# A change to a kernel

A Trainium2 kernel in Tile. Each change is traced through the code before it is run; then its result is given, and at the end why.

## The inputs

From the reference program:

~~~python
D_MODEL = 1024
BATCH = 1
SEQ = 2048
DEPTH = 1
D_MIX = 2 * D_MODEL
D_ATT = D_MIX // 2
ATT_HEAD_DIM = 64
ATT_HEADS = D_ATT // ATT_HEAD_DIM
ATT_STEPS = 128
DILATIONS = (1, 4, 16)
D_SSM = D_MIX - D_ATT
SSM_HEAD_DIM = 64
SSM_HEADS = D_SSM // SSM_HEAD_DIM
SSM_GROUPS = 2
SSM_STATE = 128
CONV_WIDTH = 4
CHUNK = 128
D_CONV = D_SSM + 2 * SSM_GROUPS * SSM_STATE
D_IN_PROJ = 4 * D_ATT + D_SSM + D_CONV + SSM_HEADS
SPLITS = (D_ATT, 2 * D_ATT, 3 * D_ATT, 4 * D_ATT, 4 * D_ATT + D_SSM, 4 * D_ATT + D_SSM + D_CONV)
NORM_EPS = 1e-5
kernel_name = 'hybrid_dilated_attn_ssd_block'
_drawn_inputs = setup_inputs
def setup_inputs(seed: int = 0) -> dict:
    key = jax.random.key(seed)
    ks = jax.random.split(key, 14)
    beta = (8.0 * DEPTH) ** -0.25
    f32 = jnp.float32
    x = jax.random.normal(ks[0], (BATCH, SEQ, D_MODEL), f32)
    col_scale = np.ones((D_IN_PROJ,), np.float32)
    col_scale[2 * D_ATT:3 * D_ATT] = beta
    col_scale[4 * D_ATT + D_SSM:4 * D_ATT + 2 * D_SSM] = beta
    w_in = jax.random.normal(ks[1], (DEPTH, D_MODEL, D_IN_PROJ), f32) * (D_MODEL ** -0.5) * jnp.asarray(col_scale)
    conv_w = jax.random.normal(ks[2], (DEPTH, CONV_WIDTH, D_CONV), f32) * (CONV_WIDTH ** -0.5)
    conv_b = 0.02 * jax.random.normal(ks[3], (DEPTH, D_CONV), f32)
    dt0 = jnp.exp(jax.random.uniform(ks[4], (DEPTH, SSM_HEADS), f32, math.log(1e-3), math.log(1e-1)))
    dt_bias = dt0 + jnp.log(-jnp.expm1(-dt0))
    a_log = jnp.log(jax.random.uniform(ks[5], (DEPTH, SSM_HEADS), f32, 1.0, 16.0))
    d_skip = 1.0 + 0.1 * jax.random.normal(ks[6], (DEPTH, SSM_HEADS), f32)
    att_norm_g = 1.0 + 0.1 * jax.random.normal(ks[7], (DEPTH, D_ATT), f32)
    ssm_norm_g = 1.0 + 0.1 * jax.random.normal(ks[8], (DEPTH, D_SSM), f32)
    w_out = jax.random.normal(ks[9], (DEPTH, D_MIX, D_MODEL), f32) * (D_MIX ** -0.5) * beta
    ln_g = 1.0 + 0.1 * jax.random.normal(ks[10], (DEPTH, D_MODEL), f32)
    ln_b = 0.02 * jax.random.normal(ks[11], (DEPTH, D_MODEL), f32)
    return {'x': x, 'w_in': w_in, 'conv_w': conv_w, 'conv_b': conv_b, 'dt_bias': dt_bias,
            'a_log': a_log, 'd_skip': d_skip, 'att_norm_g': att_norm_g, 'ssm_norm_g': ssm_norm_g,
            'w_out': w_out, 'ln_g': ln_g, 'ln_b': ln_b}
def setup_inputs(seed=0):
    import zlib
    import numpy as np
    out = dict(_drawn_inputs(seed))
    spreads = {}
    factors = {'conv_b': 3.806, 'ln_b': 2.849, 'd_skip': 2.683}
    for name, (base, spread) in spreads.items():
        noise = np.random.default_rng([zlib.crc32(name.encode()), seed]).standard_normal(out[name].shape)
        drawn = base * np.exp(spread * noise) if base else spread * noise
        out[name] = __import__('jax').numpy.asarray(drawn.astype(out[name].dtype))
    for name, factor in factors.items():
        out[name] = (out[name] * factor).astype(out[name].dtype)
    return out
~~~

## The kernel

This version passes the check below. Parts that the changes do not touch are left out, as marked.

~~~python
from contextlib import ExitStack
import numpy as np
import concourse.bass as bass
import concourse.tile as tile
from concourse import mybir
from concourse._compat import with_exitstack
F32 = mybir.dt.float32
F32R = mybir.dt.float32r
AF = mybir.ActivationFunctionType
OP = mybir.AluOpType
PSUM = bass.MemoryType.PSUM
DRAM = bass.MemoryType.DRAM
S = 2048
D = 1024
NR = 16
NJ = 128
BIG = 1.0e30
EPS = 1e-5
RR = [4 * (r % 4) + r // 4 for r in range(NR)]
OPTS = dict(schedule_with_timeline_sim=True)
ALPHA = float(np.float32(2.0 ** 0.25))
@with_exitstack
def hybrid_layer(ctx, tc, xT, xc, w52, wv, convw, convb, dtb, alog, dskp, gcol, wout,
                 lng, lnb, tabs, cst, out):
    nc = tc.nc
    def dap(t, off, ap):
        return bass.AP(tensor=t.tensor, offset=t.offset + off, ap=ap)
    ORDER = [*range(8, 16), *range(8)]
    consts = ctx.enter_context(tc.tile_pool(name="consts", bufs=1))
    dram = ctx.enter_context(tc.tile_pool(name="scr", bufs=1, space=DRAM))
    def dtile(name, shape):
        return dram.tile(shape, F32, name=name, tag=name)
# ... lines 33 to 36 left out
    d_wc = dtile("d_wc", [12, 7, 128, 1024])
    d_dt = dtile("d_dt", [128, 16, 16])
    d_xs = [dtile(f"d_xs{g}", [16, 128, 4, 128]) for g in range(2)]
    d_zs = [dtile(f"d_zs{g}", [16, 128, 2, 4, 64]) for g in range(2)]
# ... lines 41 to 50 left out
    ident = consts.tile([128, 128], F32, name="ident")
    one = consts.tile([128, 1], F32, name="one")
    nc.gpsimd.memset(one, 1.0)
    epst = consts.tile([128, 1], F32, name="epst")
    nc.gpsimd.memset(epst, EPS)
    gc = consts.tile([128, 16], F32, name="gc")
    def evac(i, o, a):
        if i % 2:
            nc.vector.tensor_copy(o, a)
        else:
            nc.scalar.copy(o, a)
    LEFT = ("B11", "T1", "B21", "T2", "B22", "T4", "T3")
    with ExitStack() as c1:
        sm = c1.enter_context(tc.tile_pool(name="sm", bufs=1))
        pp = c1.enter_context(tc.tile_pool(name="pp", bufs=5, space=PSUM))
        ss = c1.enter_context(tc.tile_pool(name="ss", bufs=3, space=PSUM))
        tri = sm.tile([128, 128], F32, name="tri")
        cw = sm.tile([128, 12, 4], F32, name="cw")
        cb = sm.tile([128, 12], F32, name="cb")
        dsk = sm.tile([128, 8], F32, name="dsk")
        tp = c1.enter_context(tc.tile_pool(name="tp", bufs=1, reuse_waits="tile"))
        def operand(nm):
            return [tp.tile([128, 4, 512], F32R, name=f"T{nm}{x}") for x in "hl"]
        def keep_T(nm, a):
            nc.sync.dma_start(d_T[0, nm][a].rearrange("p k t -> p (k t)"),
                              T0[nm][a].bitcast(F32).rearrange("p k t -> p (k t)"))
        vstage = ExitStack()
        ts = vstage.enter_context(tc.tile_pool(name="ts", bufs=1, reuse_waits="tile"))
        vp = vstage.enter_context(tc.tile_pool(name="vp", bufs=1, side="right", reuse_waits="tile"))
        T0 = {nm: operand(nm) for nm in ("B11", "B21", "B22")}
        B12 = [vp.tile([128, 4, 512], F32R, name=f"B12{x}") for x in "hl"]
        second = [operand(f"T{c}") for c in range(1, 5)]
        def x_op(k, i, a):
            if i:
                return second[k // 2][a][:, 2 * (k % 2):2 * (k % 2) + 2]
            left, right = (T0["B11"], B12) if k < 4 else (T0["B21"], T0["B22"])
            return left[a][:, k % 4], right[a][:, k % 4]
        COLS = ((0, 352), (352, 344), (696, 344))
        vw, vr, rows = {}, {}, {}
        def ask_v(pc, k):
            c0, w = COLS[pc]
            vr[k] = vp.tile([128, 352], F32, name="vraw", bufs=5)[:, 0:w]
            nc.gpsimd.dma_start(vr[k], wv[:, k, c0:c0 + w])
        def conv_v(pc, k):
            w, raw = COLS[pc][1], vr[k]
            vw[k] = vh, vl = [vp.tile([128, 352], F32R, name=f"v{p}{k}")[:, 0:w] for p in "hl"]
            nc.scalar.copy(vh, raw)
            nc.gpsimd.tensor_tensor(vl, raw, vh.bitcast(F32), op=OP.subtract)
        def ask_rows(key, src, cuts=1):
            rows[key] = st = ts.tile([128, 1024], F32, name="st", bufs=5)
            w = 1024 // cuts
            for c in range(cuts):
                nc.gpsimd.dma_start(st[:, w * c:w * c + w], src[:, w * c:w * c + w])
        def ask_x(k, i, cuts=1):
            ask_rows(("x", k, i), xT[k * 128:(k + 1) * 128, i * 1024:(i + 1) * 1024], cuts)
        def conv_x(k, i, cuts=1):
            st = rows["x", k, i].rearrange("p (a t) -> p a t", a=2)
            h, l = x_op(k, i, 0), x_op(k, i, 1)
            for c in range(2 if i == 0 or cuts == 2 else 1):
                s = slice(c, c + 1) if cuts == 2 else slice(0, 2)
                hc, lc, r = (h[c], l[c], st[:, c]) if i == 0 else (h[:, s], l[:, s], st[:, s])
                nc.scalar.copy(hc, r)
                nc.vector.tensor_tensor(lc, r, hc.bitcast(F32), op=OP.subtract)
        def v_mm(ps, pc, i, r, k):
            t = slice(r % 4 * NJ, r % 4 * NJ + NJ)
            if i:
                h, l = [x_op(k, i, a)[:, r // 4, t] for a in range(2)]
            else:
                h, l = [x_op(k, i, a)[r // 4][:, t] for a in range(2)]
            ps = ps[:, 0:COLS[pc][1]]
            nc.tensor.matmul(ps, h, vw[k][0], start=(k == 0), stop=False)
            nc.tensor.matmul(ps, h, vw[k][1], start=False, stop=False)
            nc.tensor.matmul(ps, l, vw[k][0], start=False, stop=(k == 7))
        dtj = vp.tile([128, 256], F32, name="dtj")
        def v_out(ps, pc, r):
            c0, w = COLS[pc]
            if pc == 2:
                w -= 16
                nc.vector.tensor_copy(dtj[:, 16 * r:16 * r + 16], ps[:, w:w + 16])
            vt = vp.tile([128, 352], F32, name="vt", bufs=6)[:, 0:w]
            evac(r, vt, ps[:, 0:w])
            nc.sync.dma_start(dap(d_v[0], 4 * r * D + c0, [[64 * D, 32], [D, 4], [1, w]]), vt)
        def keep_second(nm, j, a):
            t = second[j + (0 if nm == "B11" else 2)][a].rearrange("p (k f) t -> p k f t", f=2)
            nc.sync.dma_start(d_T[1, nm][a][:, 2 * j:2 * j + 2], t[:, :, int(nm == "B22")].bitcast(F32))
        def ask_sums(k):
            for h in range(2):
                kk = k + 4 * h
                ask_rows(("s", k, h), xT[kk * 128:(kk + 1) * 128, 0:1024])
        def sums_first(k, c):
            if k == 0 and c == 0:
                for n in range(1, 5):
                    T0[f"T{n}"] = operand(f"T{n}")
            r = [rows["s", k, h] for h in range(2)]
            b11, b12, b21, b22 = r[0][:, 0:512], r[0][:, 512:1024], r[1][:, 0:512], r[1][:, 512:1024]
            nm, o, a, b = (("T1", b11, b12, b11), ("T3", b12, b22, b12), ("T2", b22, b22, b11),
                           ("T4", b21, b22, b21))[c]
            h, l = [t[:, k] for t in T0[nm]]
            nc.vector.tensor_tensor(o, a, b, op=OP.subtract)
            nc.scalar.copy(h, o)
            nc.vector.tensor_tensor(l, o, h.bitcast(F32), op=OP.subtract)
        def sums_load(pool, p, k):
            r = [pool.tile([128, 1024], F32, name="st", bufs=2) for _ in range(2)]
            for h in range(2):
                kk = k + 4 * h
                nc.sync.dma_start(r[h], xT[kk * 128:(kk + 1) * 128, p * 1024:(p + 1) * 1024])
            return r
        def sums_part(pool, p, k, r, c):
            b11, b12, b21, b22 = r[0][:, 0:512], r[0][:, 512:1024], r[1][:, 0:512], r[1][:, 512:1024]
            nm, o, a, b = (("T1", b11, b12, b11), ("T3", b12, b22, b12), ("T2", b22, b22, b11),
                           ("T4", b21, b22, b21))[c]
            nc.vector.tensor_tensor(o, a, b, op=OP.subtract)
            t = pool.tile([128, 2, 512], F32R, name="to", bufs=2)
            nc.scalar.copy(t[:, 0], o)
            nc.vector.tensor_tensor(t[:, 1], o, t[:, 0].bitcast(F32), op=OP.subtract)
            nc.sync.dma_start(dap(d_T[p, nm], k * 512, [[2048, 128], [128 * 2048, 2], [1, 512]]), t.bitcast(F32))
        def split_w(e, hf, raw, t, store=True):
            g = gc[:, e:e + 1]
            nc.scalar.activation(t[:, 0], raw, AF.Copy, scale=g)
            nc.vector.scalar_tensor_tensor(t[:, 1], raw, g, t[:, 0].bitcast(F32), op0=OP.mult, op1=OP.subtract)
            put_w = lambda queue: queue.dma_start(d_wo[e][:, :, hf * 512:hf * 512 + 512], t.bitcast(F32))
            if store:
                put_w(nc.sync)
            else:
                after(2, lambda: put_w(nc.gpsimd))
        def split_row(e, hf):
            split_w(e, hf, rows["w", e][:, 512 * hf:512 * hf + 512],
                    ts.tile([128, 2, 512], F32R, name="to", bufs=3))
        plan = {}
        def at_step(n, f):
            plan.setdefault(n, []).append(f)
        order = [(i, pc, k) for i in (1, 0) for pc in range(3) for k in range(8)]
        for n, (i, pc, k) in enumerate(order):
            if n > 3:
                at_step(n - 4, lambda pc=pc, k=k: ask_v(pc, k))
                if n < 8:
                    at_step(n - 4, lambda k=k: ask_x(k, 1))
            if n > 1:
                at_step(n - 2, lambda pc=pc, k=k: conv_v(pc, k))
                if n < 8:
                    at_step(n - 2, lambda k=k: conv_x(k, 1))
        for k in range(8):
            at_step(8 + 2 * k, lambda k=k: ask_x(k, 0))
            at_step(10 + 2 * k, lambda k=k: conv_x(k, 0))
        for e in range(8):
            n = 9 + 4 * e
# ... lines 197 to 207 left out
        def first_loads():
            nc.sync.dma_start(ident, cst[:, 0:128])
            nc.sync.dma_start(tri, cst[:, 128:256])
            nc.sync.dma_start(cw, convw)
            nc.sync.dma_start(cb, convb)
            nc.sync.dma_start(dsk, dskp)
            nc.sync.dma_start(gc, gcol)
        at_step(2, first_loads)
        E = mybir.EngineType
        QUEUES = {E.PE, E.DVE, E.Activation, E.Pool}
        with tc.manual_schedule(engines=QUEUES):
            for k in range(4):
                ask_v(0, k)
                ask_x(k, 1, 2 if k == 0 else 1)
            for k in range(2):
                conv_v(0, k)
                conv_x(k, 1, 2 if k == 0 else 1)
            for n, (i, pc, k) in enumerate(order):
                if k == 0:
                    pst = [pp.tile([128, 512], F32, name="pp") for _ in range(5)]
                    pst += [ss.tile([128, 512], F32, name="ss") for _ in range(3)]
                for f in plan.pop(n, ()):
                    f()
                for r in range(8):
                    v_mm(pst[r], pc, i, r, k)
                if k == 7:
                    for r in range(8):
                        v_out(pst[r], pc, 8 * i + r)
            nc.sync.dma_start(d_dt.rearrange("j r h -> j (r h)"), dtj)
        vstage.close()
        wp = c1.enter_context(tc.tile_pool(name="wp", bufs=7, reuse_waits="tile"))
        wr = c1.enter_context(tc.tile_pool(name="wr", bufs=7, reuse_waits="tile"))
        ev = c1.enter_context(tc.tile_pool(name="ev", bufs=6, reuse_waits="tile"))
        def token_side(p):
            T = []
            def step(nm):
                def f():
                    T.append([tp.tile([128, 4, 512], F32R, name=f"T{nm}{x}") for x in "hl"])
                    for a, t in enumerate(T[-1]):
                        nc.gpsimd.dma_start(t.rearrange("p k t -> p (k t)"),
                                            d_T[p, nm][a].rearrange("p k t -> p (k t)"))
                return f
            return T, [step(nm) for nm in LEFT]
        def column_load(ct0, ct1, queue=nc.gpsimd, part=False):
            q = {}
            def load(nm, ct, h):
                q[nm] = wr.tile([128, 4, 128], F32, name="wr")
                queue.dma_start(q[nm], w52[ct][:, 4 * h:4 * h + 4, :])
            def first():
                q["S1"] = wr.tile([128, 4, 128], F32, name="wr")
                load("A11", ct0, 0)
            if part:
                return q, [lambda: load("A11", ct0, 0), lambda: load("A12", ct0, 1), lambda: load("A22", ct1, 1)]
            return q, [first, lambda: load("A12", ct0, 1), lambda: load("A22", ct1, 1), lambda: load("A21", ct1, 0)]
        SUMS = (1, 3, 4, 6)
        def column_side(q, save=None):
            W = []
            tt = lambda o, a, b, op=OP.subtract: nc.vector.tensor_tensor(q[o], q[a], q[b], op=op)
            def slot():
                W.append(wp.tile([128, 2, 4, 128], F32R, name="w"))
            def two(i, nm):
                t = W[i]
                nc.scalar.copy(t[:, 0], q[nm])
                nc.gpsimd.tensor_tensor(t[:, 1], q[nm], t[:, 0].bitcast(F32), op=OP.subtract)
                if save is not None and i in SUMS:
                    nc.sync.dma_start(d_wc[save, i], t.bitcast(F32).rearrange("p a k c -> p (a k c)"))
            def sums():
                tt("S1", "A21", "A22", OP.add)
                tt("A21", "A11", "A21")
            steps = [[], [slot, lambda: two(0, "A11")], [sums, slot, slot, lambda: two(2, "A12")],
                     [lambda: two(1, "S1")], [lambda: tt("A11", "S1", "A11")],
                     [lambda: tt("A12", "A12", "A11"), slot, lambda: two(3, "A11")],
                     [slot, lambda: two(4, "A12")], [slot, lambda: two(5, "A22")], [slot, lambda: two(6, "A21")]]
            return W, [lambda fs=fs: [f() for f in fs] for fs in steps]
        def column_reload(u, q):
            W = []
            def step(i):
                t = wp.tile([128, 2, 4, 128], F32R, name="w")
                if i in SUMS:
                    nc.gpsimd.dma_start(t.rearrange("p a k c -> p (a k c)"), d_wc[u, i])
                else:
                    nm = {0: "A11", 2: "A12", 5: "A22"}[i]
                    nc.scalar.copy(t[:, 0], q[nm])
                    nc.gpsimd.tensor_tensor(t[:, 1], q[nm], t[:, 0].bitcast(F32), op=OP.subtract)
                W.append(t)
            return W, [lambda: None] + [lambda i=i: step(i) for i in range(7)]
        later, count = {}, [0]
        def after(n, f):
            later.setdefault(count[0] + n, []).append(f)
        def flush():
            while later.get(count[0]):
                later[count[0]].pop(0)()
            count[0] += 1
        def products(W, T, fin, to=None):
            def mm(ps, i, start=True):
                w, (th, tl) = W[i], T[i]
                for k in range(4):
                    nc.tensor.matmul(ps, w[:, 0, k], th[:, k], start=start and k == 0, stop=False,
                                     skip_group_check=not start)
                    nc.tensor.matmul(ps, w[:, 0, k], tl[:, k], start=False, stop=False,
                                     skip_group_check=not start)
                    nc.tensor.matmul(ps, w[:, 1, k], th[:, k], start=False, stop=(k == 3),
                                     skip_group_check=not start)
            def keep(ps):
                e = ev.tile([128, 512], F32, name="ev")
                nc.scalar.copy(e, ps)
                return e
            def put(ci, q, a, e, op=OP.add):
                if to:
                    v = lambda x: x.rearrange("p (s j) -> p s j", j=NJ)
                    nc.vector.tensor_tensor(to(ci, q), v(a), v(e), op=op)
                else:
                    nc.vector.tensor_tensor(e, a, e, op=op)
                after(1, lambda: fin(ci, q, e))
            pa, pd, pc, pb = [pp.tile([128, 512], F32, name="pp") for _ in range(4)]
# ... lines 323 to 344 left out
        def fin_z(p, i):
            def f(ci, q, e):
                nc.scalar.activation(e, e, AF.Silu)
                s = 512 * (2 * p + q)
                nc.sync.dma_start(d_za[i + ci][:, s:s + 512], e)
            return f
        def fin_qk(p, i, to):
            def f(ci, q, e):
                s = 512 * (2 * p + q)
                nc.sync.dma_start(to[i + ci][:, s:s + 512], e)
            return f
        def fin_zs(p, i):
            t = cp.tile([128, 16, 2, 8, 8], F32, name="ez", bufs=1)
            def f(ci, q, e):
                nc.scalar.activation(t[:, :, ci, 4 * q:4 * q + 4].rearrange("p n r j -> p r n j"),
                                     e.rearrange("p (r n j) -> p r n j", r=4, j=8), AF.Silu)
                if (ci, q) == (1, 0):
                    nc.sync.dma_start(dap(d_zs[i // 4], 256 * p + i % 4 * 64,
                                          [[512, 128], [128 * 512, 16], [1, 128]]),
                                      t.rearrange("p n c r j -> p n (c r j)"))
            return f
        def fin_u(i):
            def f(ci, q, e):
                nc.sync.dma_start(d_cu[i + ci][:, q], e)
            return f
        def conv_tile(i, U):
            u = cp.tile([128, 19, NJ], F32, name="U", bufs=2)
            for tb in range(2):
                nc.gpsimd.dma_start(u[:, 3 + tb:19:4, :], d_cu[i][:, tb].rearrange("p (s j) -> p s j", j=NJ))
            nc.gpsimd.dma_start(u[:, 0, 1:NJ], d_cu[i][:, 1, 3 * NJ:4 * NJ - 1])
            nc.gpsimd.memset(u[:, 0:3, 0:1], 0.0)
            U.append(u)
        def conv_fin(i, U):
            def f(ci, q, e):
                nc.vector.tensor_copy(U[ci][:, 1 + q, 1:NJ], U[ci][:, 17 + q, 0:NJ - 1])
                if (ci, q) in ((1, 0), (0, 1)):
                    for n, g in enumerate(conv_steps(U[ci], i + ci)):
                        after((0, 1, 2, 3, 5)[n] + 4 * ci, g)
            return f
        def conv_steps(U, i):
            acc = []
            def first():
                acc.append(cp.tile([128, NR, NJ], F32, name="acc", bufs=1))
                nc.scalar.activation(acc[0], U[:, 0:16, :], AF.Copy, scale=cw[:, i, 0:1])
            def tap(j):
                return lambda: nc.vector.scalar_tensor_tensor(acc[0], U[:, j:j + 16, :], cw[:, i, j:j + 1], acc[0],
                                                              op0=OP.mult, op1=OP.add)
# ... lines 392 to 405 left out
        dts = sm.tile([128, 16, 16], F32, name="dts")
        cs = sm.tile([128, 16, 16], F32, name="cs")
        een = sm.tile([128, 16, 16], F32, name="een")
        dec = sm.tile([128, 16, 16], F32, name="dec")
        def decays(dp):
            ones = dp.tile([128, 128], F32, name="ones")
            nc.gpsimd.memset(ones, 1.0)
            dtbt = dp.tile([128, 16], F32, name="dtbt")
            nc.sync.dma_start(dtbt, dtb)
            al = dp.tile([128, 16], F32, name="al")
            nc.sync.dma_start(al, alog)
            bb = lambda a: a[:, None, :].to_broadcast([128, 16, 16])
            v3 = lambda a: a.rearrange("p (n h) -> p n h", h=16)
            xr = dp.tile([128, 16, 16], F32, name="xr")
            for r in range(NR):
                nc.sync.dma_start(xr[8 * r:8 * r + 8], dap(d_dt, r * 16, [[256, 8], [2048, 16], [1, 16]]))
            yield
            nc.vector.tensor_tensor(xr, xr, bb(dtbt), op=OP.add)
            u = dp.tile([128, 16, 16], F32, name="u")
            nc.scalar.activation(u, xr, AF.Abs)
            nc.scalar.activation(u, u, AF.Exp, scale=-1.0)
            z = dp.tile([128, 16, 16], F32, name="z")
            nc.vector.tensor_scalar(z, u, 2.0, None, op0=OP.add)
            nc.vector.reciprocal(z, z)
            nc.vector.tensor_tensor(z, z, u, op=OP.mult)
            z2 = dp.tile([128, 16, 16], F32, name="z2")
            nc.vector.tensor_tensor(z2, z, z, op=OP.mult)
            h = dp.tile([128, 16, 16], F32, name="h")
            nc.vector.tensor_scalar(h, z2, 2.0 / 17, 2.0 / 15, op0=OP.mult, op1=OP.add)
            for m in (13, 11, 9, 7, 5, 3, 1):
                nc.vector.tensor_tensor(h, h, z2, op=OP.mult)
                nc.vector.tensor_scalar(h, h, 2.0 / m, None, op0=OP.add)
            nc.vector.tensor_tensor(h, h, z, op=OP.mult)
            nc.vector.tensor_scalar(xr, xr, 0.0, None, op0=OP.max)
            nc.vector.tensor_tensor(dts, xr, h, op=OP.add)
            nc.scalar.activation(al, al, AF.Exp)
            nc.vector.tensor_scalar(al, al, -1.0, None, op0=OP.mult)
            adt = dp.tile([128, 16, 16], F32, name="adt")
            nc.vector.tensor_tensor(adt, dts, bb(al), op=OP.mult)
            yield
            pc = ss.tile([128, 512], F32, name="ss")
            a2 = adt.rearrange("p n h -> p (n h)")
            nc.tensor.matmul(pc[:, 0:256], tri, a2, start=True, stop=True)
            nc.tensor.matmul(pc[:, 256:512], ones, a2, start=True, stop=True)
            nc.vector.tensor_copy(cs, v3(pc[:, 0:256]))
            nc.vector.tensor_tensor(een, v3(pc[:, 256:512]), cs, op=OP.subtract)
            nc.scalar.activation(een, een, AF.Exp)
            nc.scalar.activation(dec, v3(pc[:, 256:512]), AF.Exp)
            yield
            pt2 = ss.tile([128, 512], F32, name="ss")
            for i in range(2):
                nc.tensor.transpose(pt2[:, i * 128:(i + 1) * 128],
                                    cs.rearrange("p n h -> p (n h)")[:, i * 128:(i + 1) * 128], ident)
            cst2 = dp.tile([128, 2, 128], F32, name="cst2")
            nc.vector.tensor_copy(cst2, pt2[:, 0:256].rearrange("p (i l) -> p i l", l=128))
            nc.sync.dma_start(dap(d_cs, 0, [[128, 128], [128 * 128, 2], [1, 128]]), cst2)
        def copy_v(b):
            nc.gpsimd.dma_start(d_v[1][b], dap(d_v[0], (b % 4 * 512 + b // 4 * 16) * D, [[64 * D, 8], [1, 16 * D]]))
# ... lines 464 to 466 left out
        def ssd_load(n, g):
            A = dict(n=n, g=g)
            A["csb"] = csb = sd.tile([128, 8, 128], F32, name="csb", bufs=1)
            A["xs"] = xs = sd.tile([128, 4, 128], F32, name="xs", bufs=2)
            nc.scalar.dma_start(xs, d_xs[g][n])
            A["bc"] = bc = sd.tile([128, 2, 128], F32, name="bc", bufs=2)
            nc.scalar.dma_start(bc, d_bc[g][:, n])
            nc.scalar.dma_start(csb, dap(d_cs, (n * 16 + g * 8) * 128, [[0, 128], [128, 8], [1, 128]]))
            return A
        def ssd1(A):
            n, g, xs, bc, csb = [A[k] for k in ("n", "g", "xs", "bc", "csb")]
            px = ss.tile([128, 512], F32, name="ss")
            for c in range(4):
                nc.tensor.transpose(px[:, c * 128:(c + 1) * 128], xs[:, c, :], ident)
            A["xdt"] = xdt = sd.tile([128, 512], F32, name="xdt")
            nc.vector.tensor_tensor(h64(xdt), h64(px), b64(dts, n, g), op=OP.mult)
            A["pb"] = pb = ss.tile([128, 512], F32, name="ss")
            nc.tensor.transpose(pb[:, 0:128], bc[:, 0, :], ident)
            nc.tensor.matmul(pb[:, 128:256], bc[:, 0, :], bc[:, 1, :], start=True, stop=True)
            if n < 15:
                A["bs"] = bs = [sd.tile([128, 128], F32R, name=f"bs{p}", bufs=2) for p in "hl"]
                nc.scalar.copy(bs[0], pb[:, 0:128])
                A["xde"] = xde = sd.tile([128, 512], F32, name="xde")
                nc.gpsimd.tensor_tensor(h64(xde), h64(xdt), b64(een, n, g), op=OP.mult)
            A["mt"] = mt = sd.tile([128, 8, 128], F32, name="mt")
            for h in range(8):
                nc.scalar.activation(mt[:, h, :], csb[:, h, :], AF.Relu, scale=-1.0,
                                     bias=cs[:, n, 8 * g + h:8 * g + h + 1])
        def ssd2(A):
            n, g, csb, mt, pb = [A[k] for k in ("n", "g", "csb", "mt", "pb")]
# ... lines 497 to 501 left out
            if n < 15:
                A["xds"] = xds = [sd.tile([128, 512], F32R, name=f"xde{p}") for p in "hl"]
                nc.scalar.copy(xds[0], A["xde"])
                nc.gpsimd.tensor_tensor(xds[1], A["xde"], xds[0].bitcast(F32), op=OP.subtract)
            if n:
                A["e2"] = e2 = sd.tile([128, 4, 128], F32, name="e2")
# ... lines 508 to 510 left out
        def ssd3(A):
            g = A["g"]
            A["xd"] = xd = sd.tile([128, 4, 128], F32, name="xd")
            A["zt"] = zt = sd.tile([128, 2, 4, 64], F32, name="zt", bufs=1)
            nc.scalar.dma_start(zt, d_zs[g][A["n"]])
        def ssd4(A):
            n, g, xdt, mt, xd = [A[k] for k in ("n", "g", "xdt", "mt", "xd")]
            if n:
                po = ss.tile([128, 512], F32, name="ss")
# ... lines 520 to 522 left out
                y = sd.tile([128, 4, 128], F32, name="y")
                nc.vector.tensor_tensor(y, v4(po), A["e2"], op=OP.mult)
                if n < 15:
                    nc.gpsimd.tensor_tensor(h64(H[g]), h64(H[g]), b64(dec, n, g), op=OP.mult)
            pd = ss.tile([128, 512], F32, name="ss")
            for h in range(8):
# ... lines 529 to 536 left out
        def ssd5(A):
            n, g, xd, zt = [A[k] for k in ("n", "g", "xd", "zt")]
            if n < 15:
                bs, xds = A["bs"], A["xds"]
                pst = ss.tile([128, 512], F32, name="ss")
                for i, (a, b) in enumerate(((0, 0), (0, 1), (1, 0))):
                    nc.tensor.matmul(pst, bs[a], xds[b], start=(i == 0), stop=(i == 2))
                if n:
                    nc.vector.tensor_tensor(H[g], H[g], pst, op=OP.add)
                else:
                    nc.vector.tensor_copy(H[g], pst)
            yz = xd.rearrange("p c (h l) -> p c h l", h=2)
            nc.vector.tensor_tensor(yz, yz, zt.rearrange("p h c l -> p c h l"), op=OP.mult)
# ... lines 550 to 558 left out
        base = {"c": 40, "s": 32, "q": 0, "k": 8, "z": 24}
        cts = [(base[k] + i, base[k] + i + 1) for _, (k, i) in jobs]
        T = [T0[nm] for nm in LEFT]
        q, steps_ = column_load(*cts[0])
        for f in steps_:
            f()
        W, prep = column_side(q)
        for f in prep:
            f()
        q, steps_ = column_load(*cts[1])
        for f in steps_:
            f()
        units = [(n, g) for n in range(16) for g in range(2)]
        spots = [7 * 23 + 63 * i // 13 if i < 13 else 7 * 32 + 4 * (i - 13) for i in range(32)]
        SSD, sd, H, q2, U2, Un = {}, None, None, None, None, None
        def ssd_plan():
            nonlocal sd, H
            cps.close()
            sd = c1.enter_context(tc.tile_pool(name="sd", bufs=1, side="right", reuse_waits="tile"))
            H = [sd.tile([128, 512], F32, name=f"H{g}") for g in range(2)]
            def load(i):
                SSD[i] = ssd_load(*units[i])
            for i, at in enumerate(spots):
                n0 = at - count[0]
                after(n0 - 3, lambda i=i: load(i))
                for d, f in ((0, ssd1), (1, ssd2), (2, ssd3), (3, ssd4), (4, ssd5)):
                    after(n0 + d, lambda i=i, f=f: f(SSD[i]))
        cps = ExitStack()
        cp = cps.enter_context(tc.tile_pool(name="cpa", bufs=1, side="right", reuse_waits="tile"))
        E = mybir.EngineType
        with tc.manual_schedule(engines={E.PE, E.DVE, E.Activation, E.Pool}):
            sub = ExitStack()
            dps = decays(sub.enter_context(tc.tile_pool(name="dtp", bufs=1, side="right", reuse_waits="tile")))
            next(dps)
            def wout_load(j):
                raw = sums.tile([128, 512], F32, name="woraw", bufs=3)
                nc.scalar.dma_start(raw, wout[j // 2 * 128:j // 2 * 128 + 128, j % 2 * 512:j % 2 * 512 + 512])
                after(3, lambda: split_w(j // 2, j % 2, raw, sums.tile([128, 2, 512], F32R, name="wot", bufs=4), False))
# ... lines 597 to 602 left out
            sums = sub.enter_context(tc.tile_pool(name="sums", bufs=1, side="right", reuse_waits="tile"))
            raws = {0: sums_load(sums, 1, 0)}
            for m, (ph, (kind, i)) in enumerate(jobs):
                p = ph % 2
                nT = T
                if m + 1 < len(jobs):
                    ph2 = jobs[m + 1][0]
                    if ph2 == 2 and ph2 == ph:
                        nW, prep = column_reload(m + 1 - 32, q)
                    else:
                        u = rest.index(jobs[m + 1][1]) if ph2 == 1 and jobs[m + 1][1] in rest[1:] else None
                        nW, prep = column_side(q, u)
                    for j, f in enumerate(prep):
                        after(j, f)
                    if ph2 != ph:
# ... lines 618 to 620 left out
                if m + 2 < len(jobs):
                    q2, steps_ = column_load(*cts[m + 2], nc.scalar, m + 2 > 32)
                    for n, f in zip((3, 4, 6, 7), steps_):
                        after(n, f)
                if 10 < m + 1 < len(jobs) and jobs[m + 1][1][0] == "c":
# ... lines 626 to 655 left out
                if m == 4:
                    sub.close()
                    sums = sub.enter_context(tc.tile_pool(name="wo", bufs=1, side="right", reuse_waits="tile"))
                if m == 9:
                    sub.close()
                    cps.close()
                    cp = cps.enter_context(tc.tile_pool(name="cpb", bufs=1, side="right", reuse_waits="tile"))
            while any(later.values()):
                flush()
    with ExitStack() as c2:
        qk = [c2.enter_context(tc.tile_pool(name=f"qk{i}", bufs=1, side="right", reuse_waits="tile")) for i in range(2)]
        stp = c2.enter_context(tc.tile_pool(name="stp", bufs=2, side="right", reuse_waits="tile"))
        cm_ = c2.enter_context(tc.tile_pool(name="cm", bufs=1, side="right", reuse_waits="tile"))
        psN = c2.enter_context(tc.tile_pool(name="psN", bufs=1, space=PSUM, reuse_waits="tile"))
        io = c2.enter_context(tc.tile_pool(name="io", bufs=1, reuse_waits="tile"))
        psS = c2.enter_context(tc.tile_pool(name="psS", bufs=4, space=PSUM, reuse_waits="tile"))
        psT = c2.enter_context(tc.tile_pool(name="psT", bufs=2, space=PSUM, reuse_waits="tile"))
        f2 = lambda a: a.rearrange("p r j -> p (r j)")
        f4 = lambda a: a.rearrange("p a b j -> p (a b j)")
        def load_pair(pr):
            A = {"pr": pr, "num": [], "tab": {}, "v": {}, "vs": {}}
            A["st"] = stp.tile([128, 192], F32, name="st")
            return A
        def load_x(A, x):
            t = qk[A["pr"] % 2].tile([128, NR, NJ], F32, name=x)
            nc.gpsimd.dma_start(f2(t), (d_q if x == "q" else d_k)[A["pr"]])
            A[x] = {0: t} if x == "q" else t
        def load_tab(A, d):
            pr = A["pr"]
            tb = A["tab"][d] = io.tile([128, 2, (128, 320, 320)[d]], F32, name=f"tb{d}", bufs=1)
            c0 = (0, 128, 448)[d]
            nc.sync.dma_start(tb, tabs[2 * pr:2 * pr + 2, :, c0:c0 + tb.shape[2]].rearrange("h p c -> p h c"))
        def load_v(A, x, d):
            o, t, c0 = int(x == "vs"), io.tile([128, 16, 128], F32, name=x, bufs=3), A["pr"] * 128
            A[x][d] = t
            if d == 0:
                for j in range(4):
                    nc.gpsimd.dma_start(t[j:128:4], dap(d_v[0], j * D + c0, [[64 * D, 32], [4 * D, 16], [1, 128]]))
            else:
                nc.gpsimd.dma_start(t[:, 0:16 - o], dap(d_v[d % 2], 64 * o * D + c0,
                                                        [[D, 128], [128 * D, 16 - o], [1, 128]]))
        def stat(A, k, d, h, blk):
            kh = 2 * k + h
            if d == 0:
                c = kh * 16 + blk
            elif d == 1:
                c = 64 + blk // 4 * 16 + kh * 4 + blk % 4
            else:
                c = 128 + kh * 16 + blk
            return A["st"][:, c:c + 1]
        def first(d, qd, b):
            return d == 0 or qd == 0 and (d == 1 or b == 0)
        def permute(A, d):
            src, t = A["q"][0], io.tile([128, 16, 128], F32, name="ex", bufs=3)
# ... lines 710 to 720 left out
        def cols(d, qd, half, i):
            w = 128 if first(d, qd, 2 * i + half) else 192
            return slice(384 - w, 384) if i else slice(0, w)
        def keys(A, d, qd, bq, h, a):
            k, f = A["k"][64 * h:64 * h + 64], first(d, qd, bq)
            if d == 0:
                return k[:, 4 * qd + bq, :]
            w = 16 if d == 1 else 4
            j = 2 * w * (qd if d == 1 else 4 * qd + bq)
            lo, hi = (j, j + 2 * w) if f else (j + w * (a - 2), j + w * (a + 1))
            k = k[:, 4 * bq:4 * bq + 4, lo:hi] if d == 1 else k[:, :, lo:hi]
            return k.rearrange("p r (c j) -> p c r j", j=4)
        def scores(A, d, qd, half):
            P = io.tile([128, 2, 512], F32, name="P", bufs=3)
            tab = A["tab"][d]
            sp = [psS.tile([128, 512], F32, name="S") for h in range(2)]
            for i in range(2):
                blk, cs = 4 * qd + 2 * i + half, cols(d, qd, half, i)
                for h in range(2):
                    for a in range(2):
                        o, kv = sp[h][64 * a:64 * a + 64, cs], keys(A, d, qd, 2 * i + half, h, a)
                        if d:
                            o = o.rearrange("p (c r j) -> p c r j", r=kv.shape[2], j=4)
                        nc.tensor.matmul(o, A["q"][d][64 * h:64 * h + 64, blk, 64 * a:64 * a + 64], kv,
                                         start=True, stop=True)
            for h in range(2):
                for i in range(2):
                    blk, cs = 4 * qd + 2 * i + half, cols(d, qd, half, i)
                    t = tab[:, h, 0:128] if cs.stop - cs.start == 128 else tab[:, h, 128:320]
                    nc.vector.tensor_tensor_reduce(P[:, h, cs], sp[h][:, cs], t, -0.125, 3.0e38, OP.add, OP.min,
                                                   accum_out=stat(A, 0, d, h, blk))
            for h in range(2):
                for i in range(2):
                    blk, cs = 4 * qd + 2 * i + half, cols(d, qd, half, i)
                    p = P[:, h, cs]
                    nc.scalar.activation(p, p, AF.Exp, bias=stat(A, 0, d, h, blk), scale=-1.0,
                                         accum_out=stat(A, 1, d, h, blk))
            return P
        def warm(A):
            ps = psT.tile([128, 512], F32, name="T")
            x = A["k"]
            for n in range(2):
                nc.tensor.matmul(ps, x[:, 0, :], x[:, 4:8, :].rearrange("p r j -> p (r j)"), start=True, stop=True)
        def transposes(d, qd, half, P):
            tp = psT.tile([128, 2, 2, 128], F32, name="T")
# ... lines 766 to 768 left out
            pt = io.tile([128, 2, 2, 128], F32, name="PT", bufs=4)
# ... lines 770 to 773 left out
            tc_ = psT.tile([128, 2, 2, 128], F32, name="T")
            for h in range(2):
                nc.tensor.transpose(tc_[:, 0, h], P[:, h, 128:256], ident)
            pc = io.tile([128, 2, 128], F32, name="PC", bufs=2)
# ... lines 778 to 780 left out
        def values(A, d, qd, half, pts):
            pt, pc = pts
            if half == 0:
                if qd == 0:
                    A["num"].append(cm_.tile([128, NR, NJ], F32, name="num", bufs=6))
                A["N"] = [psN.tile([128, 512], F32, name=f"N{i}") for i in range(2)]
# ... lines 787 to 789 left out
            def mm(o, l, r, start):
                nc.tensor.matmul(o, l, r, start=start, stop=True, skip_group_check=True)
# ... lines 792 to 822 left out
        def statistics(A, part):
            pr, st, dst = A["pr"], A["st"], d_st[A["pr"]]
            w = (128, 64)[part]
            ps = psT.tile([128, 512], F32, name="T")
            nc.tensor.transpose(ps[0:w, 0:128], st[:, 128 * part:128 * part + w], ident)
            t = cm_.tile([128, 128], F32, name="sT", bufs=1)
# ... lines 829 to 842 left out
        def gather(A):
            cm = A["cm"] = cm_.tile([128, 3, 2, 32], F32, name="cm")
            nc.gpsimd.dma_start(cm, dap(d_st[A["pr"]], 0, [[32, 128], [2 * S, 6], [1, 32]]))
        def weights(A, part):
            m_, s_ = A["cm"][:, :, 0], A["cm"][:, :, 1]
            if part == 0:
                mm = A["mm"] = cm_.tile([128, 32], F32, name="mm")
# ... lines 850 to 861 left out
        def combine(A, k):
# ... lines 863 to 867 left out
            if k in (0, 1, 3):
                d = k - k // 2
                wb = A["wb"] = cm_.tile([128, NR, NJ], F32, name="wb", bufs=3)
# ... lines 871 to 879 left out
            elif last:
                for i in range(4):
                    u7.append(io.tile([128, 2, 2, 128], F32, name="PT", bufs=4).rearrange("p a b t -> p (a b) t"))
                    eng.tensor_tensor(u7[i].rearrange("p n (r j) -> p r n j", j=8), pv(A["acc"])[:, :, 4 * i:4 * i + 4],
                                      pv(zt7)[:, :, 4 * i:4 * i + 4], op=OP.mult)
            else:
                zt = cm_.tile([128, NR, NJ], F32, name="wb", bufs=3)
                nc.sync.dma_start(f2(zt), d_za[pr])
                u = f2(cm_.tile([128, NR, NJ], F32, name="wb", bufs=3))
# ... lines 889 to 893 left out
        W, SP, u7, free, os_ = {}, {}, [], [], []
        def big(name, dt=F32R):
            pool, n = ring[name]
            return f2(pool.tile([128, NR, NJ], dt, name=name.split("_")[0], bufs=n))
        def load_w(e, hf, name=None):
            if name:
                W[e] = big(name).rearrange("p (a c) -> p a c", a=2)
            s = slice(0, D) if hf is None else slice(hf * 512, hf * 512 + 512)
            nc.gpsimd.dma_start(W[e][:, :, s], d_wo[e][:, :, s])
        def row():
            return f2(io.tile([128, 2, 512], F32, name="P", bufs=3))
        def part(t, a):
            return t[:, a * D:a * D + D].rearrange("p (c t) -> p c t", t=128)
        def fetch_raw(n, br, u=None):
            u = raw[n, br] = (row() if u is None else u).rearrange("p (c t) -> p c t", t=128)
            queue = nc.gpsimd if (n, br) in ((3, 1), (0, 0), (1, 0)) else nc.sync
            if br:
                for g in range(2):
                    queue.dma_start(u[:, 4 * g:4 * g + 4], d_us[g][n])
            else:
                queue.dma_start(u[:, 0:7], d_ua[n])
        def split(n, br, cs=slice(0, 8), parts=(0, 1)):
            if (n, br) not in SP:
                SP[n, br] = free.pop(0)
            u, t = raw[n, br], SP[n, br]
            if not br and cs.stop == 8:
                nc.vector.tensor_copy(u[:, 7, :], u7[n // 4][:, n % 4])
            if 0 in parts:
                nc.scalar.copy(part(t, 0)[:, cs], u[:, cs])
            if 1 in parts:
                (nc.gpsimd if (n, br) == (0, 1) else nc.vector).tensor_tensor(
                    part(t, 1)[:, cs], u[:, cs], part(t, 0)[:, cs].bitcast(F32), op=OP.subtract)
        def squares(n, br):
            u = raw.pop((n, br))
            nc.scalar.activation(u, u, AF.Square)
            tbs.append(tbs.pop(0))
            sr[n, br] = f2(io.tile([128, 2, 128], F32, name=tbs[0], bufs=1))[:, 0:128]
            nc.vector.tensor_reduce(sr[n, br], u.rearrange("p c t -> p t c"), axis=mybir.AxisListType.X, op=OP.add)
        def residual(n):
            o = O[n] = os_[n // 2][:, n % 2 * D:n % 2 * D + D] if n < 4 else O.pop(n - 4)
            (nc.gpsimd if n < 4 else nc.sync).dma_start(o, xc[n * 128:(n + 1) * 128, :])
        def scaled(n):
            nc.scalar.activation(O[n], O[n], AF.Copy, scale=ALPHA)
# ... lines 937 to 939 left out
        def product(n, br, hf):
# ... lines 941 to 943 left out
            name, pool = banks[0]
            banks.append(banks.pop(0))
            ps = pool.tile([128, 512], F32, name=name)
            for e in range(8):
# ... lines 948 to 951 left out
            if hf:
                free.append(SP.pop((n, br)))
                return ps
            pns.append(pns.pop(0))
            pn = psN.tile([128, 512], F32, name=pns[0])
            nc.tensor.matmul(pn[:, 0:1], sr.pop((n, br)), one, start=True, stop=True)
            r = small[:, 8 * n + br:8 * n + br + 1]
            nc.scalar.activation(r, pn[:, 0:1], AF.Sqrt, bias=epst, scale=1.0 / D)
            nc.vector.reciprocal(r, r)
            return ps
        def add(n, br, hf, ps):
            r, o = small[:, 8 * n + br:8 * n + br + 1], O[n][:, hf * 512:hf * 512 + 512]
            nc.vector.scalar_tensor_tensor(o, ps, r, o, op0=OP.mult, op1=OP.add)
# ... lines 965 to 986 left out
        O = {}
        pairs = {}
        STEPS = {(0, 0, 0): (None, "v", 0, 2), (0, 0, 1): (None, "vs", 0, 2), (1, 0, 0): (0, "q", 1),
                 (1, 1, 0): (1, "k", 1), (1, 2, 0): (2, "v", 1, 0), (1, 3, 0): (3, None, 0), (2, 0, 0): (None, "v", 1, 1),
                 (2, 1, 0): (4, "vs", 1, 1), (2, 2, 0): (5, None, 0)}
        LOADS = {(0, 0, 1): ((8, None, "k_0"), (9, None, "q_0")), (1, 0, 0): ((10, None, "ex"),),
# ... lines 993 to 996 left out
        TA = 2
        E = mybir.EngineType
        with tc.manual_schedule(engines={E.PE, E.DVE, E.Activation, E.Pool}):
            for i in range(len(todo) + TA + 1):
# ... lines 1001 to 1020 left out
                if i > TA:
                    pr, d, qd, half = todo[i - TA - 1]
                    values(pairs[pr], d, qd, half, pts.pop(i - TA - 1))
                    if (d, qd, half) == (1, 3, 1):
                        statistics(pairs[pr], 0)
# ... lines 1026 to 1052 left out
                    if at == (2, 0, 0):
                        zt7 = cm_.tile([128, NR, NJ], F32, name="num", bufs=6)
                        nc.gpsimd.dma_start(f2(zt7), d_za[7])
                        X = big("ex", F32)
# ... lines 1057 to 1063 left out
            A = pairs[7]
            small = stp.tile([128, 192], F32, name="st")
# ... lines 1066 to 1082 left out
            adds = []
            for i, (k, hf) in enumerate(items):
                n, br = ops[k]
                ps = product(n, br, hf)
# ... lines 1087 to 1090 left out
                if i == 2:
                    for j in range(2):
                        scaled(j)
                    add(*adds.pop(0))
                    add(*adds.pop(0))
                if i > 4:
                    while adds:
                        add(*adds.pop(0))
                if br == 0 and hf:
                    norm(n)
# ... lines 1101 to 1116 left out
                if i == 4:
                    for j in range(3, 6):
                        combine(A, j)
                    for e, name in enumerate(("num", "vs", "v", "wb", "num", "wb", "num")):
                        load_w(1 + e, 0, name)
                        if e == 2:
# ... lines 1123 to 1140 left out
    def fill(lo, qpos, kpos, dil):
        steps = qpos - kpos
        ok = (steps >= 0) & (steps <= 128)
        for h in range(16):
            t[h, :, lo:lo + steps.shape[1]] = np.where(ok, np.float32(-8.0) * slopes[h] * (steps * dil).astype(np.float32),
                                                       np.float32(-8.0 * BIG))
# ... lines 1147 to 1156 left out
def _consts():
    c = np.zeros((128, 256), np.float32)
    p = np.arange(128)
    tl = 16 * (p % 8) + np.array(RR)[p // 8]
    c[:, 0:128] = np.eye(128)
    c[:, 128:256] = tl[:, None] <= tl[None, :]
    return c
def _arrays(x, w_in, conv_w, conv_b, dt_bias, a_log, d_skip, att_norm_g, ssm_norm_g, w_out, ln_g, ln_b):
    A = {}
# ... lines 1166 to 1183 left out
def kernel(**inputs):
# ... lines 1185 to 1188 left out
    args = [nc.dram_tensor(n, a.shape, mybir.dt.from_np(a.dtype), kind="ExternalInput").ap()
            for n, a in arrays.items()]
    args.append(nc.dram_tensor("out_0_dram", (S, D), F32, kind="ExternalOutput").ap())
# ... lines 1192 to 1197 left out
~~~

## The check

Each version is built for the chip and then run in the instruction-level simulator with its race detector on. The run must end, and the outputs must be finite and agree with the reference within bounds. A version can fail by a data race, a semaphore race, a deadlock, NaN or inf, wrong values, a read of memory that it has not written, or a refusal by the build. The simulator fills memory that was never written with NaN and refuses most reads of bytes that still belong to an earlier tile. Tile gives a tile its slot at its first write; tiles of one tag take their slots in the order in which the code first writes them, while other ready work may be reordered; a deadlock over slots is found when the kernel is built.

## Change 1, to the kernel above

~~~diff
--- before.py
+++ after.py
@@ -74,8 +74,8 @@
         def keep_T(nm, a):
             nc.sync.dma_start(d_T[0, nm][a].rearrange("p k t -> p (k t)"),
                               T0[nm][a].bitcast(F32).rearrange("p k t -> p (k t)"))
-        vstage = ExitStack()
-        ts = vstage.enter_context(tc.tile_pool(name="ts", bufs=1, reuse_waits="tile"))
+        vstage, early = ExitStack(), ExitStack()
+        ts = early.enter_context(tc.tile_pool(name="ts", bufs=1, reuse_waits="tile"))
         vp = vstage.enter_context(tc.tile_pool(name="vp", bufs=1, side="right", reuse_waits="tile"))
         T0 = {nm: operand(nm) for nm in ("B11", "B21", "B22")}
         B12 = [vp.tile([128, 4, 512], F32R, name=f"B12{x}") for x in "hl"]
@@ -89,7 +89,7 @@
         vw, vr, rows = {}, {}, {}
         def ask_v(pc, k):
             c0, w = COLS[pc]
-            vr[k] = vp.tile([128, 352], F32, name="vraw", bufs=5)[:, 0:w]
+            vr[k] = vp.tile([128, 352], F32, name="vraw", bufs=3)[:, 0:w]
             nc.gpsimd.dma_start(vr[k], wv[:, k, c0:c0 + w])
         def conv_v(pc, k):
             w, raw = COLS[pc][1], vr[k]
@@ -213,31 +213,6 @@
             nc.sync.dma_start(dsk, dskp)
             nc.sync.dma_start(gc, gcol)
         at_step(2, first_loads)
-        E = mybir.EngineType
-        QUEUES = {E.PE, E.DVE, E.Activation, E.Pool}
-        with tc.manual_schedule(engines=QUEUES):
-            for k in range(4):
-                ask_v(0, k)
-                ask_x(k, 1, 2 if k == 0 else 1)
-            for k in range(2):
-                conv_v(0, k)
-                conv_x(k, 1, 2 if k == 0 else 1)
-            for n, (i, pc, k) in enumerate(order):
-                if k == 0:
-                    pst = [pp.tile([128, 512], F32, name="pp") for _ in range(5)]
-                    pst += [ss.tile([128, 512], F32, name="ss") for _ in range(3)]
-                for f in plan.pop(n, ()):
-                    f()
-                for r in range(8):
-                    v_mm(pst[r], pc, i, r, k)
-                if k == 7:
-                    for r in range(8):
-                        v_out(pst[r], pc, 8 * i + r)
-            nc.sync.dma_start(d_dt.rearrange("j r h -> j (r h)"), dtj)
-        vstage.close()
-        wp = c1.enter_context(tc.tile_pool(name="wp", bufs=7, reuse_waits="tile"))
-        wr = c1.enter_context(tc.tile_pool(name="wr", bufs=7, reuse_waits="tile"))
-        ev = c1.enter_context(tc.tile_pool(name="ev", bufs=6, reuse_waits="tile"))
         def token_side(p):
             T = []
             def step(nm):
@@ -403,10 +378,6 @@
                     t = d_bc[i % 2]
                     nc.sync.dma_start(dap(t, ((i - 8) // 2) * 128, [[4096, 128], [256, 16], [1, 128]]), o2)
             return [first, tap(1), tap(2), tap(3), last]
-        dts = sm.tile([128, 16, 16], F32, name="dts")
-        cs = sm.tile([128, 16, 16], F32, name="cs")
-        een = sm.tile([128, 16, 16], F32, name="een")
-        dec = sm.tile([128, 16, 16], F32, name="dec")
         def decays(dp):
             ones = dp.tile([128, 128], F32, name="ones")
             nc.gpsimd.memset(ones, 1.0)
@@ -558,13 +529,47 @@
         jobs += [(2, x) for x in rest]
         base = {"c": 40, "s": 32, "q": 0, "k": 8, "z": 24}
         cts = [(base[k] + i, base[k] + i + 1) for _, (k, i) in jobs]
+        E = mybir.EngineType
+        QUEUES = {E.PE, E.DVE, E.Activation, E.Pool}
+        with tc.manual_schedule(engines=QUEUES):
+            for k in range(4):
+                ask_v(0, k)
+                ask_x(k, 1, 2 if k == 0 else 1)
+            for k in range(2):
+                conv_v(0, k)
+                conv_x(k, 1, 2 if k == 0 else 1)
+            for n, (i, pc, k) in enumerate(order):
+                if k == 0:
+                    pst = [pp.tile([128, 512], F32, name="pp") for _ in range(5)]
+                    pst += [ss.tile([128, 512], F32, name="ss") for _ in range(3)]
+                for f in plan.pop(n, ()):
+                    f()
+                if n == 42:
+                    early.close()
+                    wp = c1.enter_context(tc.tile_pool(name="wp", bufs=7, reuse_waits="tile"))
+                    wr = c1.enter_context(tc.tile_pool(name="wr", bufs=7, reuse_waits="tile"))
+                    q, steps_ = column_load(*cts[0])
+                    for f in steps_:
+                        f()
+                    W, prep = column_side(q)
+                if n > 43:
+                    for f in prep[:4 if n == 45 else 2]:
+                        f()
+                    del prep[:4 if n == 45 else 2]
+                for r in range(8):
+                    v_mm(pst[r], pc, i, r, k)
+                if k == 7:
+                    for r in range(8):
+                        v_out(pst[r], pc, 8 * i + r)
+            nc.sync.dma_start(d_dt.rearrange("j r h -> j (r h)"), dtj)
+        vstage.close()
+        ev = c1.enter_context(tc.tile_pool(name="ev", bufs=6, reuse_waits="tile"))
+        late = c1.enter_context(tc.tile_pool(name="late", bufs=1))
+        dts = late.tile([128, 16, 16], F32, name="dts")
+        cs = late.tile([128, 16, 16], F32, name="cs")
+        een = late.tile([128, 16, 16], F32, name="een")
+        dec = late.tile([128, 16, 16], F32, name="dec")
         T = [T0[nm] for nm in LEFT]
-        q, steps_ = column_load(*cts[0])
-        for f in steps_:
-            f()
-        W, prep = column_side(q)
-        for f in prep:
-            f()
         q, steps_ = column_load(*cts[1])
         for f in steps_:
             f()
~~~

### Trace

1. The hunks in order:
   - `vstage, early = ExitStack(), ExitStack()`: pool `ts` moves to its own stack, `early`. `vp` (side right) stays in `vstage`.
   - Tag `vraw` in `vp`: `bufs=5` becomes `bufs=3`, 1408 bytes per partition per slot.
   - The V-stage manual block, `vstage.close()` and pools `wp`, `wr`, `ev` leave their old place.
   - `dts`, `cs`, `een`, `dec` (1 KiB each) leave `sm`.
   - The block reappears after `cts`. At `n == 42` it closes `ts`, opens `wp` and `wr`, loads the first column and builds `prep`. For n > 43 it runs `prep` in pieces. After it come `ev` and a new pool `late` holding the four decay tiles. The old un-interleaved load and prep are deleted.

2. Names moved. `dts`, `cs`, `een`, `dec`, `ev`, `wp` and `wr` are used inside nested functions, which look them up when called. `column_load` and `column_side` are defined above the new block, and `wr`/`wp` are bound at n = 42 before either is called. `split_w` uses `after`, but with `store` left True the `split_row` path does not reach it. `cts` stands just above the block. The names close.

3. Prep trips. `column_side` returns 9 steps. `order` has 2*3*8 = 48 entries, n = 0..47.
   - n = 44 takes 2, n = 45 takes 4, n = 46 takes 2, and n = 47 takes the last 1. All 9 run.
   - `[slot, lambda: two(0,"A11")]` reads `q["A11"]`, loaded at n = 42. `sums` writes `S1` from `A21` and `A22`, both loaded.
   - `first` calls `wr.tile` for `S1` without a write, so its slot comes at the `tt("S1", ...)` write. `wr` has 7 slots and five tiles are made here, so nothing is short.
   - `wp` takes 7 `slot` calls, which is 7 slots.

   The weights are complete before `products` reads them.

4. Closing `ts` at n = 42. Plan entries for 42 run before `early.close()`. The printed entries end at `at_step(10 + 2 * k, ...)` = 24 for x. The `e` loop starts at `n = 9 + 4 * e`, at most 37, but the lines that follow (197 to 207) are left out. Whether a later entry touches `ts` is not printed, so this stays open and carries no weight. On the left side `ts` is the top pool, since `vp` is on the right, so the stack order is legal.

5. Space during n = 42..47, in bytes per partition:
   - `tp`: three operands and four T operands, two tiles each at 8192: 14 * 8192 = 114688.
   - `vp`: B12 16384, vraw 3 * 1408 = 4224, v tiles 16 * 1408 = 22528, dtj 1024, vt 6 * 1408 = 8448. The sum is 52608.
   - `wp` 7 * 4096 = 28672 and `wr` 7 * 2048 = 14336, together 43008.
   - Printed `consts` and `sm`: ident 512, one and epst 4 each, gc 64, tri 512, cw 192, cb 48, dsk 32, about 1.4 KiB.

   The total is near 211.7 thousand. The Trainium skill's SBUF page gives about 208 KiB usable, which is 212992. It fits by roughly 1.2 KiB. A fourth vraw slot would not have fitted, which explains the cut to 3.

6. Does the cut to 3 slots suit the order of `vraw` use? Hand-run the prologue on the Pool queue, with Pool in `QUEUES` and so in `manual_schedule`:
   - k = 0: `ask_v(0, 0)` issues `nc.gpsimd.dma_start(vr[0], ...)`, slot 0; then the `ask_x` DMAs.
   - k = 1: vraw slot 1.
   - k = 2: vraw slot 2.
   - k = 3: `ask_v(0, 3)` is the fourth vraw tile. All three slots are held, and no `conv_v` has been written yet.

   With five slots the fourth had a home. With three it needs the first tile's release.

7. Who releases slot 0? Its readers are in `conv_v(0, 0)`: `nc.scalar.copy(vh, raw)` and `nc.gpsimd.tensor_tensor(vl, raw, vh.bitcast(F32), op=OP.subtract)`. The second is on Pool. It is written after the whole `for k in range(4)` loop, so after the fourth DMA on the same queue. The DMA's issue must wait on Pool for that subtract. The Trainium skill's DMA page says any semaphore wait of a DMA happens on the issuing sequencer before dispatch, so the DMA engine does not take the wait away from Pool. The subtract stands behind the waiting DMA in Pool's fixed order. That is a cycle: DMA 3 -> release of tile 0 -> Pool subtract -> DMA 3.

8. Could reordering free it? The block is under `with tc.manual_schedule(engines=QUEUES)`, where `QUEUES = {E.PE, E.DVE, E.Activation, E.Pool}`, so the written order holds on Pool. Outside such a block the subtract for k = 0 might be taken earlier; here it may not. The Activation copy can run, but it alone does not release the tile.

9. Steady state, for comparison. `plan[0]` receives `conv_v` for n = 2 first (added when the loop is at n = 2), then `ask_v` for n = 4. So `conv_v(0,2)` precedes the fifth ask, and after it tiles 3 and 4 are outstanding. Three slots would serve from there on. At n = 43 the last ask is for 47 and the last conv falls at 45, again within three. Only the prologue of four asks breaks the count.

10. Other tags of the prologue: `st` keeps `bufs=5` with four asks, so `ask_x` is not short. The first read of the v tiles by `v_mm` needs `conv_v`, which is never reached on Pool.

11. The `late` pool. `ev` and `late` go above `wr` on the left, over bytes that `vp` held. `vstage.close()` precedes both, so their first writes wait on the released `vp` tiles. The four decay tiles are written in `decays`, which runs later, and are read afterwards. No fault is visible here.

12. Weighing. The certain fault is at the fourth `vraw` tile, the first few instructions of Pool's order: three slots, four writes queued, and the releasing Pool subtract behind the fourth. Slots are settled when the kernel is built, so the build should report a deadlock before any value is computed. The unseen `ts` uses after n = 42 and the narrow space margin rank below it. The one doubt is whether the builder holds Pool DMAs to the manual order. The forecast is a deadlock.

Verdict before the run: it deadlocks (chance of passing: 10 in 100).

### Result

The version deadlocked.

~~~text
DeadlockException: Deadlock detected!
Tile vraw_201 (needed by I-202, InstDMACopy from kernel.py::93) is waiting for a slot of tag 'vraw' (without tag= or offset=, a tile's tag is its name) of pool 'vp' (bufs=3); all of that tag's slots are held by vraw_188, vraw_193, vraw_197.
If the tiles on a line above must be live at the same time, raise bufs= for their tag or give some of them another tag.
  line 1197, in kernel: with tile.TileContext(nc, **OPTS) as tc:
~~~

## Trying a fix

Steps 6 and 7 found this fault. `vraw_201` is the fourth ask, `ask_v(0, 3)`, needed by the DMA I-202. The holders `vraw_188`, `vraw_193` and `vraw_197` are asks 0 to 2 with `bufs=3`. The fourth ask has to follow `conv_v(0, 0)`; a fourth slot would overrun step 5's total.

~~~diff
--- before.py
+++ after.py
@@ -534,8 +534,11 @@
         with tc.manual_schedule(engines=QUEUES):
             for k in range(4):
-                ask_v(0, k)
+                if k < 3:
+                    ask_v(0, k)
                 ask_x(k, 1, 2 if k == 0 else 1)
             for k in range(2):
                 conv_v(0, k)
+                if k == 0:
+                    ask_v(0, 3)
                 conv_x(k, 1, 2 if k == 0 else 1)
             for n, (i, pc, k) in enumerate(order):
~~~

The Pool subtract of `conv_v(0, 0)` now stands before the fourth `vraw` DMA, so tile 0 can be released. From step 0 each conversion precedes the next ask, with two tiles outstanding afterwards, so three slots serve. The `st` asks keep their count and order. No bytes are added. The risks left are the narrow space margin of roughly 1.3 thousand bytes and a left-out use of `ts` after n = 42, which the deadlock may have hidden. A pass is likelier. Chance of passing: 80 in 100.

The patched version passed the check.

The run confirms that one conversion ahead of the fourth `vraw` ask closes the cycle with `bufs=3` kept; it was not run on a chip. The patch cures the fault for the check. It gives up only the request for the fourth tile ahead of `conv_v(0, 0)`, which three slots cannot hold.

## Why change 1 failed

The rule that decides the case is Tile's: a tag has `bufs` slots, and a slot is free again only after the last use of its tile. In a `manual_schedule` block that names Pool, a reader written behind the waiting DMA on Pool cannot be moved ahead of it. Before the change `bufs=5` held all four asks of the prologue, so none had to wait for a release.

On a chip. The build stops while the instructions are being ordered, so no program exists and nothing reaches a chip.

The trace in hindsight. The forecast of a deadlock was right, and steps 6 to 8 decided it. Recounted, these hold: 48 entries in `order`, prep pieces of 2, 4, 2 and 1, seven `wp` slots, 52608 bytes in `vp`, and two outstanding tiles after each ask from step 0 on.

Step 4 left open whether unprinted lines use `ts` after `n == 42`, and step 5 found a narrow space margin. The patched version keeps both and passes, so neither fails this check. Step 12's doubt, whether Pool DMAs are held to the manual order, is settled by the runs: the written order deadlocked, and moving one ask behind one conversion cured it.

To carry over. When a change lowers `bufs` for a tag inside a `manual_schedule` block, count the tiles of that tag that are written before the first of them is released, in the prologue as well as in the steady state. When they outnumber the slots, check whether the last use of the tile to be released is written behind the waiting write on the same engine, or waits for something that is.
